# Dilated grouped attention with cached samples, gated recurrence and MLP block

A Trainium2 kernel in raw Bass, and a series of changes to it. Each change is traced through the code, then its result is given.

The kernel runs three phases, `prepare`, `attention` and `dense`, which reuse the same SBUF region from `phase_base`. `prepare` normalises the input, splits it into the high and low parts `act_hi` and `act_lo`, and builds the position-bias rows and prompt tables in DRAM with a one-hot matmul. `attention` lets every engine walk the same schedule of four heads by three dilation groups by nine slots. In it the tensor engine projects and forms logits and values, the scalar engine takes exponentials, the vector and pool engines normalise and merge the groups through their log-sums, and the sync queue loads and stores. Hand-overs within a phase are explicit semaphore counts, offset by `BUMP` in the last two phases, and `dense` streams split weights through double-buffered slots for the recurrence, MLP and gating products.

## The inputs

The reference program's inputs, by name, type and shape:

~~~text
x_prompt: float32 [1, 1024, 1024]
x_sample: float32 [8, 4, 1024]
p_prompt: float32 [1, 1, 1024, 256]
p_sample: float32 [1, 8, 4, 256]
cache_kv1: float32 [1, 8, 128, 2, 4, 128]
cache_kv2: float32 [1, 8, 512, 2, 4, 128]
cache_kv3: float32 [1, 8, 1024, 2, 4, 128]
state_conv: float32 [1, 8, 3, 1024]
state_lru: float32 [1, 8, 1024]
rel_bias: float32 [32, 12]
g_mix: float32 [1, 1024]
w_in: float32 [1, 1024, 8704]
g_q: float32 [1, 128]
g_k: float32 [1, 128]
w_oa: float32 [1, 512, 1024]
w_conv: float32 [1, 4, 1024]
b_conv: float32 [1, 1024]
w_rg_a: float32 [1, 16, 64, 64]
b_rg_a: float32 [1, 1024]
w_rg_i: float32 [1, 16, 64, 64]
b_rg_i: float32 [1, 1024]
lam: float32 [1, 1024]
w_ob: float32 [1, 1024, 1024]
w_o: float32 [1, 1024, 1024]
g_mlp: float32 [1, 1024]
w_up: float32 [1, 1024, 4096]
w_down: float32 [1, 4096, 1024]
g_ple: float32 [1, 1024]
w_ple_gate: float32 [1, 1024, 1024]
w_ple_in: float32 [1, 256, 1024]
~~~

## The kernel

This version passes the check below. Parts that the changes do not touch are left out, as marked.

~~~python
import math
from contextlib import ExitStack
import numpy as np
import concourse.bass as bass
from concourse import mybir
ALU = mybir.AluOpType
ACT = mybir.ActivationFunctionType
F32 = mybir.dt.float32
F32R = mybir.dt.float32r
AX_X = mybir.AxisListType.X
P = 128
D = 1024
KD = D // P
NP_ = 1024
DB, DS = 8, 4
NS = DB * DS
T = NP_ + NS
NCH = 3
CH = T // NCH
HD = 128
HG = 4
NG = 3
DIL = (1, 4, 16)
STRIDE = (1, 4, 8)
CK = (128, 128, 64)
CSLOT = (DB, NS, NS)
NT = NP_ // P
TL = NT
EPS = 1e-6
SCALE = HD ** -0.5
NEG = -1e30
BUCKETS = 32
MAXD = 2048
TOEP = 384
SB = DS + P
TB = TOEP + DS * SB
VEC = {"g_mix": 0, "g_mlp": 8, "g_ple": 16, "b_conv": 24, "b_a": 32, "b_i": 40, "lam": 48, "w_conv": 56}
NVEC = 88
BUMP = 16
PAIRS = 5
SLOTS = 9
# ... lines 42 to 47 left out
def bias_selection():
    sel = np.zeros((BUCKETS + 1, NG, TB), np.float32)
    for g, dil in enumerate(DIL):
        def fill(at, slot):
            if slot is None:
                sel[BUCKETS, g, at] = NEG
            else:
                sel[t5_bucket(dil * slot), g, at] = 1.0
        for j in range(TOEP):
            slot = 2 * P - 1 - j
            if g == 2:
                fill(j, slot // 2 if slot >= 0 and slot % 2 == 0 else None)
            else:
                fill(j, slot if 0 <= slot <= P else None)
        for t in range(DS):
            base = TOEP + t * SB
            for u in range(DS):
                seen = u <= t if g == 0 else u == t
                fill(base + u, t - u if seen else None)
            for c in range(P):
                slot = P + t - c if g == 0 else CK[g] - c
                fill(base + DS + c, slot if 0 < slot <= P else None)
    return sel
def build(nc, a):
    with ExitStack() as ctx:
        cursor = [16512]
        def alloc(name, shape, dt=F32):
            size = 4 * int(np.prod(shape[1:]))
            t = nc.alloc_sbuf_tensor_at(name, list(shape), dt, offset=cursor[0])
            cursor[0] += (size + 31) // 32 * 32
            return t
        ident_at = cursor[0]
        ident = alloc("ident", [P, P])
        ones = alloc("ones", [P, P])
        vec = alloc("vec", [P, NVEC])
        clam = alloc("clam", [P, KD])
        c_eps = alloc("c_eps", [P, 1])
        act_at = cursor[0]
        act_hi_flat = alloc("act_hi", [P, KD * T + P - NS], F32R)
        act_lo_flat = alloc("act_lo", [P, KD * T + P - NS], F32R)
        act_hi = act_hi_flat[:, 0:KD * T].rearrange("p (k t) -> p k t", t=T)
        act_lo = act_lo_flat[:, 0:KD * T].rearrange("p (k t) -> p k t", t=T)
        phase_base = cursor[0]
        def sem(name):
            return ctx.enter_context(nc.semaphore(name))
        def vcol(name, k):
            return vec[:, VEC[name] + k:VEC[name] + k + 1]
        bias_dram = nc.dram_tensor("bias_dram", (NG, HG, TB), F32, kind="Internal").ap()
        table_dram = nc.dram_tensor("table_dram", (NG, HG, P, TOEP), F32, kind="Internal").ap()
        lse_dram = nc.dram_tensor("lse_dram", (NG * SLOTS, P), F32, kind="Internal").ap()
        att_dram = nc.dram_tensor("att_dram", (HG + 1, P, T), F32, kind="Internal").ap()
        shared = dict(
            cursor=cursor, alloc=alloc, sem=sem, vcol=vcol, ident=ident, ident_at=ident_at, ones=ones, vec=vec, clam=clam,
            c_eps=c_eps, act_at=act_at, act_hi=act_hi, act_lo=act_lo, act_hi_flat=act_hi_flat, act_lo_flat=act_lo_flat,
            bias_dram=bias_dram, table_dram=table_dram, lse_dram=lse_dram, att_dram=att_dram)
        prepare(nc, ctx, a, shared)
        cursor[0] = phase_base
        attention(nc, ctx, a, shared)
        cursor[0] = phase_base
        dense(nc, ctx, a, shared)
def prepare(nc, ctx, a, shared):
    alloc, sem, ident, ones, vec, clam, c_eps = \
        shared["alloc"], shared["sem"], shared["ident"], shared["ones"], shared["vec"], shared["clam"], shared["c_eps"]
    act_hi, act_lo, vcol, bias_dram, table_dram = shared["act_hi"], shared["act_lo"], shared["vcol"], shared["bias_dram"], shared["table_dram"]
    table_stored = sem("table_stored")
    x = alloc("x_in", [P, KD, T])
    sq = alloc("x_sq", [P, 2, T])
    ssum = alloc("x_ssum", [P, T])
    rstd = alloc("x_rstd", [P, T])
    hbuf = alloc("x_h", [P, 2, T])
    sel = alloc("bias_sel", [BUCKETS + 1, NG, TB])
    relb = alloc("relb", [BUCKETS + 1, NG * HG])
    brow = alloc("bias_rows", [HG, NG, TB])
    lt = alloc("lam_tmp", [P, 6, KD])
    HTB = TB // 2
    x_loaded, sel_loaded = [sem(f"x_loaded{k}") for k in range(KD)], sem("sel_loaded")
    const_done, relb_done = sem("const_done"), sem("relb_done")
    sq_done, sum_done, tot_psum, root_done, rstd_done = (sem(n) for n in ("sq_done", "sum_done", "tot_psum", "root_done", "rstd_done"))
    h_done, hi_done, lo_done = sem("h_done"), sem("hi_done"), sem("lo_done")
    bias_psum, bias_copied, bias_stored = sem("bias_psum"), sem("bias_copied"), sem("bias_stored")
    lam_a, lam_v, pad_done = sem("lam_a"), sem("lam_v"), sem("pad_done")
    with nc.psum_tensor("prep_tot", [P, NCH, 512], F32) as tot, nc.psum_tensor("prep_bias", [P, 2, 512], F32) as pb, \
            nc.Block() as block:
        @block.sync
        def _(sp):
            for k in range(KD):
                sp.dma_start(x[:, k], a["x_t"][:, k]).then_inc(x_loaded[k], 16)
                if k == 0:
                    sp.dma_start(vec[:], a["vecs"]).then_inc(sel_loaded, 16)
                    sp.dma_start(sel[:], a["bias_sel"]).then_inc(sel_loaded, 16)
                    sp.dma_start(relb[0:BUCKETS, :], a["rel_bias"]).then_inc(sel_loaded, 16)
            for g in range(NG):
                sp.wait_ge(bias_copied, 2 * (g + 1))
                sp.dma_start(bias_dram[g], brow[:, g, :]).then_inc(bias_stored, 16)
            sp.wait_ge(bias_stored, 16 * NG)
            for g in range(NG):
                for h in range(HG):
                    row = bias_dram[g, h]
                    src = bass.AP(row.tensor, row.offset, [[0, P], [1, TOEP]])
                    sp.dma_start(table_dram[g, h], src).then_inc(table_stored, 16)
            sp.wait_ge(table_stored, 16 * NG * HG)
        @block.gpsimd
        def _(pool):
            for padded in (shared["act_hi_flat"], shared["act_lo_flat"]):
                pool.memset(padded[:, KD * T:].bitcast(F32), 0.0).then_inc(pad_done, 1)
            pool.memset(ident[:], 0.0).then_inc(const_done, 1)
            pool.memset(ones[:], 1.0).then_inc(const_done, 1)
            pool.memset(c_eps[:], EPS).then_inc(const_done, 1)
            pool.wait_ge(const_done, 3)
            pool.memset(relb[BUCKETS:BUCKETS + 1, :], 1.0).then_inc(relb_done, 1)
            pool.wait_ge(relb_done, 1)
            pool.affine_select(out=ident[:], in_=ident[:], compare_op=ALU.not_equal, fill=1.0, base=0,
                               pattern=[[-1, P]], channel_multiplier=1).then_inc(const_done, 1)
            for k in range(KD):
                pool.wait_ge(hi_done, k + 1)
                pool.tensor_tensor(act_lo[:, k], hbuf[:, k % 2], act_hi[:, k].bitcast(F32), ALU.subtract).then_inc(lo_done, 1)
        @block.scalar
        def _(act):
            act.wait_ge(sel_loaded, 16 * 3)
            act.activation(lt[:, 0], vec[:, VEC["lam"]:VEC["lam"] + KD], ACT.Abs).then_inc(lam_a, 1)
            act.wait_ge(lam_a, 1)
            act.activation(lt[:, 1], lt[:, 0], ACT.Exp, scale=-1.0).then_inc(lam_a, 1)
            for k in range(KD):
                act.wait_ge(x_loaded[k], 16)
                if k >= 2:
                    act.wait_ge(sum_done, k - 1)
                act.activation(sq[:, k % 2], x[:, k], ACT.Square).then_inc(sq_done, 1)
            act.wait_ge(const_done, 4)
            for c in range(NCH):
                act.wait_ge(tot_psum, c + 1)
                act.activation(rstd[:, c * CH:(c + 1) * CH], tot[:, c, 0:CH], ACT.Sqrt, bias=c_eps[:], scale=1.0 / D).then_inc(root_done, 1)
            for k in range(KD):
                act.wait_ge(h_done, k + 1)
                act.activation(act_hi[:, k], hbuf[:, k % 2], ACT.Copy).then_inc(hi_done, 1)
        @block.vector
        def _(dve):
            dve.wait_ge(lam_a, 2)
            n = [0]
            def chain(ins):
                n[0] += 1
                ins.then_inc(lam_v, 1)
                dve.wait_ge(lam_v, n[0])
            y, z, z2, acc = lt[:, 1], lt[:, 2], lt[:, 3], lt[:, 4]
            chain(dve.tensor_scalar(z2, y, 2.0, None, ALU.add))
            chain(dve.reciprocal(acc, z2))
            chain(dve.tensor_tensor(z, y, acc, ALU.mult))
            chain(dve.tensor_tensor(z2, z, z, ALU.mult))
            chain(dve.tensor_scalar(acc, z2, 1.0 / 17, 1.0 / 15, ALU.mult, ALU.add))
            for odd in (13, 11, 9, 7, 5, 3, 1):
                chain(dve.tensor_tensor(acc, acc, z2, ALU.mult))
                chain(dve.tensor_scalar(acc, acc, 1.0 / odd, None, ALU.add))
            chain(dve.tensor_tensor(acc, acc, z, ALU.mult))
            chain(dve.tensor_scalar(lt[:, 5], vec[:, VEC["lam"]:VEC["lam"] + KD], 0.0, 8.0, ALU.min, ALU.mult))
            chain(dve.tensor_scalar(acc, acc, -16.0, None, ALU.mult))
            chain(dve.tensor_tensor(clam[:], lt[:, 5], acc, ALU.add))
            for k in range(KD):
                dve.wait_ge(sq_done, k + 1)
                if k == 0:
                    dve.tensor_copy(ssum[:], sq[:, 0]).then_inc(sum_done, 1)
                else:
                    dve.wait_ge(sum_done, k)
                    dve.tensor_tensor(ssum[:], ssum[:], sq[:, k % 2], ALU.add).then_inc(sum_done, 1)
            for g in range(NG):
                for c in range(2):
                    dve.wait_ge(bias_psum, 2 * g + c + 1)
                    dve.tensor_copy(brow[:, g, c * HTB:(c + 1) * HTB], pb[0:HG, c, 0:HTB]).then_inc(bias_copied, 1)
            for c in range(NCH):
                dve.wait_ge(root_done, c + 1)
                dve.reciprocal(rstd[:, c * CH:(c + 1) * CH], rstd[:, c * CH:(c + 1) * CH]).then_inc(rstd_done, 1)
            dve.wait_ge(rstd_done, NCH)
            for k in range(KD):
                if k >= 2:
                    dve.wait_ge(lo_done, k - 1)
                dve.scalar_tensor_tensor(out=hbuf[:, k % 2], in0=x[:, k], scalar=vcol("g_mix", k), in1=rstd[:],
                                         op0=ALU.mult, op1=ALU.mult).then_inc(h_done, 1)
            dve.wait_ge(lo_done, KD)
        @block.tensor
        def _(pe):
            pe.wait_ge(const_done, 4)
            pe.wait_ge(relb_done, 1)
            pe.wait_ge(sel_loaded, 16 * 3)
            for g in range(NG):
                for c in range(2):
                    if g:
                        pe.wait_ge(bias_copied, 2 * g - 1 + c)
                    pe.matmul(pb[0:HG, c, 0:HTB], relb[:, HG * g:HG * (g + 1)], sel[:, g, c * HTB:(c + 1) * HTB],
                              start=True, stop=True).then_inc(bias_psum, 1)
            pe.wait_ge(sum_done, KD)
            for c in range(NCH):
                pe.matmul(tot[:, c, 0:CH], ones[:], ssum[:, c * CH:(c + 1) * CH], start=True, stop=True).then_inc(tot_psum, 1)
def attention(nc, ctx, a, shared):
    alloc, sem, ident = shared["alloc"], shared["sem"], shared["ident"]
    act_hi, act_lo, c_eps = shared["act_hi_flat"], shared["act_lo_flat"], shared["c_eps"]
    bias_dram, lse_dram, att_dram = shared["bias_dram"], shared["lse_dram"], shared["att_dram"]
    w_raw = alloc("qkv_raw", [P, KD, 3 * HD])
# ... lines 243 to 262 left out
    L = alloc("L", [P, 2, 2, 2 * P])
# ... lines 264 to 277 left out
    S = {}
    for n in ("w_loaded bias_loaded kc0_loaded kc1_loaded vc_loaded a_stored b_stored lse_stored e_loaded "
              "att_stored once init init2 whi wlo proj tok_copied sq_done eps_added stats normed qkt_psum qkt_ready "
              "s_psum newb max_done nmax_done exp_done rcp_done p_norm pt_psum pt_ready o_psum o_ready lt_ready "
              "kc_used lns lse_done lse_psum lse_copied o0_saved mx_a mxd sub ex prod den_a den rec comb_a comb_b "
              "comb").split():
        S[n] = sem("at_" + n)
    with nc.Block() as bump:
        @bump.sync
        def _(sp):
            for x in S.values():
                sp.sem_inc(x, BUMP)
    def tile_cols(src, k, g, i):
        if i == TL:
            return src[:, k * T + NP_:k * T + NP_ + P]
        pr = src[:, k * T:k * T + NP_]
        if g == 0:
            return pr[:, i * P:(i + 1) * P]
# ... lines 296 to 298 left out
    def rows(i):
        return P if i < TL else NS
    def token_order(t, g):
        pr = t[:, 0:NP_]
        return pr if g == 0 else pr.rearrange("p (r m) -> p m r", r=STRIDE[g])
    def group_order(t, g):
        pr = t[:, 0:NP_]
        return pr if g == 0 else pr.rearrange("p (m r) -> p r m", r=STRIDE[g])
    def shaped(t, g, order):
        pr = t[:, 0:NP_]
        if g == 0:
            return pr
        return pr.rearrange("p (m r) -> p m r", r=STRIDE[g]) if order == "token" else pr.rearrange("p (r m) -> p r m", r=STRIDE[g])
    A_DMAS = (2, 2, 2)
    BIAS_DMAS = (3, 3, 3)
    V_DMAS = (1, 2, 2)
    def total(per_group, j, g):
        return sum(per_group) * j + sum(per_group[:g + 1])
    def keys(g, u):
        prev = (g == 0 and u > 0) or (g == 1 and u % 2 == 1)
        return (u - 1, 2) if prev else (u, 1)
    def pair_units(p):
        return (2 * p, 2 * p + 1) if p < PAIRS - 1 else (TL,)
    def blocks(g, p):
        out = []
        for x, u in enumerate(pair_units(p)):
            first, n = keys(g, u)
            out += [(x, u, b, first + b, n) for b in range(n)]
        return out
    def following(j, g):
        return (j, g + 1) if g < 2 else (j + 1, 0)
# ... lines 330 to 341 left out
    def walk(eng, body):
        for i in range(SLOTS):
            body(None, (0, 0), i)
        with eng.Fori(0, HG - 1, 1) as j:
            for g in range(NG):
                for i in range(SLOTS):
                    body((j, g), following(j, g), i)
        for g in range(NG):
            for i in range(SLOTS):
                body((HG - 1, g), following(HG - 1, g) if g < 2 else None, i)
    with ExitStack() as pctx:
        def bank(n):
            return pctx.enter_context(nc.psum_tensor("at_" + n, [P, 512], F32))
        pj = [bank("proj0"), bank("proj1"), bank("proj2")]
        ptq, pS, pPT, pO, pX = bank("qkt"), bank("s"), bank("pt"), bank("o"), bank("x")
        pLT, pSS, pLSE = pX[:, 0:NS], pX[0:NS, P:2 * P + NS], pX[0:NG * SLOTS, 384:512]
        block = pctx.enter_context(nc.Block())
        @block.sync
        def _(sp):
# ... lines 361 to 364 left out
            def load_bias(j, g):
                sp.wait_ge(S["max_done"], BUMP + PAIRS * (3 * j + g))
                hd = bias_dram[g, j]
                table = shared["table_dram"][g, j]
                table = bass.AP(table.tensor, table.offset + P - 1, [[TOEP - 1, P], [1, 2 * P]])
                sp.dma_start(bias[:], table).then_inc(S["bias_loaded"], 16)
                row = bass.AP(hd.tensor, hd.offset + TOEP, [[0, DB], [SB, DS], [1, DS]])
                sp.dma_start(bias_n[:], row).then_inc(S["bias_loaded"], 16)
                row = bass.AP(hd.tensor, hd.offset + TOEP + DS, [[0, DB], [SB, DS], [1, P]])
                sp.dma_start(bias_s[:, NS:NS + P], row).then_inc(S["bias_loaded"], 16)
            def load_cache(j, g, i):
                s = 3 * j + g
                if i < 4:
                    n = CSLOT[g] // 4
                    sp.wait_ge(S["kc_used"], BUMP + 4 * s + i - 1)
                    sp.wait_ge(S["o_psum"], BUMP + PAIRS * s)
                    sp.dma_start(kc[:, i % 2, 0:n, 0:CK[g]], a[f"kc{g}"][j, :, n * i:n * (i + 1)]).then_inc(S[f"kc{i % 2}_loaded"], 16)
                if i == 3 and g:
                    sp.wait_ge(S["prod"], BUMP + 3 * (j + 1))
                    sp.wait_ge(S["den"], BUMP + j + 1)
                    sp.dma_start(vc2[0:CK[g]], a[f"vc{g}"][j, :, 16:32]).then_inc(S["vc_loaded"], 16)
                if i == 6:
                    sp.wait_ge(S["kc_used"], BUMP + 4 * (s + 1))
                    n = min(16, CSLOT[g])
                    sp.dma_start(vc[0:CK[g], 0:n], a[f"vc{g}"][j, :, 0:n]).then_inc(S["vc_loaded"], 16)
            def store_prompt_kv(j, g):
                q = 3 * j + g
                sp.wait_ge(S["normed"], BUMP + 9 * q + NT)
                kv = a[f"kv{g}_p"][:, :, j, :]
                for c, t in ((0, ktok), (1, v[g])):
                    if g == 0:
                        sp.dma_start(kv[:, c], t[:, NT - 1]).then_inc(S["a_stored"], 16)
                    elif g == 1:
# ... lines 398 to 401 left out
            def store_sample_kv(j, g):
                q = 3 * j + g
                sp.wait_ge(S["normed"], BUMP + 9 * q + SLOTS)
                for c, t in ((0, ktok), (1, v[g])):
                    sp.dma_start(a[f"kv{g}_s"][:, c, j, :], t[0:NS, TL]).then_inc(S["b_stored"], 16)
            def load_weights(ij):
                sp.wait_ge(S["lse_copied"], BUMP + ij + 1)
# ... lines 409 to 413 left out
            def body(cur, nxt, i):
                if nxt is not None and i == 0:
                    q = 3 * nxt[0] + nxt[1]
                    if not (type(nxt[0]) is int and nxt == (HG - 1, 2)):
# ... lines 418 to 442 left out
        def _(pool):
            pool.memset(m_all[:], 0.0).then_inc(S["init"], 1)
            pool.memset(power[:], -0.5).then_inc(S["init"], 1)
            pool.memset(eps_sum[:], HD * EPS).then_inc(S["init"], 1)
            pool.memset(s_all[:], 1.0).then_inc(S["init"], 1)
            for g in range(NG):
                pool.memset(o[g][:], 0.0).then_inc(S["init"], 1)
            pool.memset(L[:], 0.0).then_inc(S["init"], 1)
            pool.memset(ktok[:], 0.0).then_inc(S["init"], 1)
            def inverse_rms(n, i):
                r, sl = rows(i), i % 3
                pool.wait_ge(S["sq_done"], BUMP + n + 1)
                pool.tensor_tensor(ss[0:r, sl], ss[0:r, sl], eps_sum[0:r], ALU.add).then_inc(S["eps_added"], 1)
                pool.wait_ge(S["eps_added"], BUMP + n + 1)
                pool.tensor_tensor(ss[0:r, sl], ss[0:r, sl], power[0:r], ALU.pow).then_inc(S["stats"], 1)
            def less_max(ij, g):
                if g == 0:
                    pool.wait_ge(S["mxd"], BUMP + ij + 1)
                    pool.wait_ge(S["e_loaded"], BUMP + 16 * (3 * (ij + 1)))
                    pool.tensor_tensor(e[:, 0], e[:, 0], mx[:], ALU.subtract).then_inc(S["sub"], 1)
                else:
                    eg = shaped(e[:, g], g, "group")
                    pool.tensor_tensor(eg, eg, group_order(mx, g), ALU.subtract).then_inc(S["sub"], 1)
                    pool.tensor_tensor(e[:, g, NP_:T], e[:, g, NP_:T], mx[:, NP_:T], ALU.subtract).then_inc(S["sub"], 1)
            def weigh(ij, g):
                if g == 0:
                    pool.wait_ge(S["ex"], BUMP + ij + 1)
                    pool.wait_ge(S["o0_saved"], BUMP + ij + 1)
                dst = o0 if g == 0 else o[g]
                pool.tensor_tensor(dst[:], dst[:], e[:, g], ALU.mult).then_inc(S["prod"], 1)
            def body(cur, nxt, i):
                if nxt is not None:
                    inverse_rms(9 * (3 * nxt[0] + nxt[1]) + i, i)
                if cur is not None:
                    j, g = cur
                    if g == 0 and 4 <= i <= 6:
                        less_max(j, i - 4)
                    if g == 0 and 7 <= i:
                        weigh(j, i - 7)
                    if g == 1 and i == 0:
                        weigh(j, 2)
            pool.wait_ge(S["init"], BUMP + 9)
            walk(pool, body)
            for g in range(NG):
                less_max(HG, g)
            for g in range(NG):
                weigh(HG, g)
        @block.scalar
        def _(act):
            def split_hi(q):
                act.wait_ge(S["w_loaded"], BUMP + 16 * (q + 1))
                act.wait_ge(S["proj"], BUMP + 9 * q)
                for k in range(KD):
                    act.activation(w_hi[:, k], w_raw[:, k], ACT.Copy).then_inc(S["whi"], 1)
            def copy_qkt(tau, step, i):
                g, r = step[1], rows(i)
                q = 3 * step[0] + g
                act.wait_ge(S["qkt_psum"], BUMP + tau + 1)
                act.wait_ge(S["s_psum"], BUMP + PAIRS * (q - 2))
                act.wait_ge(S["kc_used"], BUMP + 4 * (q - 2))
# ... lines 503 to 510 left out
            def exps(j, g, p):
                s = 3 * j + g
                act.wait_ge(S["nmax_done"], BUMP + PAIRS * s + p + 1)
                for x, u in enumerate(pair_units(p)):
                    r = rows(u)
                    n = keys(g, u)[1] * P if u < TL else NS + CK[g]
                    l = L[0:r, p % 2, x, 0:n]
                    col = g * SLOTS + u
# ... lines 519 to 539 left out
            def weights(ij):
                act.wait_ge(S["sub"], BUMP + 5 * (ij + 1))
                act.activation(e[:], e[:], ACT.Exp).then_inc(S["ex"], 1)
            def body(cur, nxt, i):
# ... lines 544 to 570 left out
        def _(dve):
            def split_lo(q):
                dve.wait_ge(S["proj"], BUMP + 9 * q)
                for k in range(KD):
                    dve.wait_ge(S["whi"], BUMP + 8 * q + k + 1)
                    dve.tensor_tensor(w_lo[:, k], w_raw[:, k], w_hi[:, k].bitcast(F32), ALU.subtract).then_inc(S["wlo"], 1)
            def scale_probs(j, g, p):
                n = PAIRS * (3 * j + g) + p
# ... lines 579 to 645 left out
            def lse_rows(ij):
                dve.wait_ge(S["lns"], BUMP + ij + 1)
                dve.tensor_tensor(lse[:], lse[:], m_all[:], ALU.add).then_inc(S["lse_done"], 1)
                dve.wait_ge(S["lse_psum"], BUMP + ij + 1)
                dve.wait_ge(S["lse_stored"], BUMP + 16 * ij)
                dve.tensor_copy(lse_row[:], pLSE).then_inc(S["lse_copied"], 1)
            def over_groups(op, ij, first, second):
                for g, done in ((1, first), (2, second)):
                    src = e[:, 0] if g == 1 else mx
                    dve.tensor_tensor(shaped(mx, g, "token"), shaped(src, g, "token"), token_order(e[:, g], g), op)
                    dve.tensor_tensor(mx[:, NP_:T], src[:, NP_:T], e[:, g, NP_:T], op).then_inc(S[done], 1)
                    if done == first:
                        dve.wait_ge(S[first], BUMP + ij + 1)
            def max_lse(ij):
                dve.wait_ge(S["e_loaded"], BUMP + 16 * (3 * (ij + 1)))
                over_groups(ALU.max, ij, "mx_a", "mxd")
            def denominators(ij):
                dve.wait_ge(S["ex"], BUMP + ij + 1)
                over_groups(ALU.add, ij, "den_a", "den")
                dve.wait_ge(S["den"], BUMP + ij + 1)
            def invert(ij, c):
                dve.reciprocal(mx[:, c * CH:(c + 1) * CH], mx[:, c * CH:(c + 1) * CH]).then_inc(S["rec"], 1)
            def combine(ij, part):
                if part == 0:
# ... lines 670 to 672 left out
                dve.tensor_tensor(shaped(o0, g, "token"), shaped(o0, g, "token"), token_order(o[g], g), ALU.add)
                dve.tensor_tensor(o0[:, NP_:T], o0[:, NP_:T], o[g][:, NP_:T], ALU.add).then_inc(S[done], 1)
                dve.wait_ge(S[done], BUMP + ij + 1)
                if part == 1:
                    dve.tensor_tensor(o0[:], o0[:], mx[:], ALU.mult).then_inc(S["comb"], 1)
            def body(cur, nxt, i):
                if nxt is not None and i == 0:
                    split_lo(3 * nxt[0] + nxt[1])
                if cur is not None and 0 <= i - 3 < PAIRS:
                    scale_probs(*cur, i - 3)
                lag = lagging(cur, nxt, i, 1)
# ... lines 684 to 687 left out
                if cur is not None:
# ... lines 689 to 692 left out
                    j, g = cur
                    if g == 0 and i == 1:
                        lse_rows(j)
                    if g == 0 and i == 3:
                        max_lse(j)
                    if g == 0 and i == 8:
                        denominators(j)
                        invert(j, 0)
                    if g == 1 and i < 2:
                        invert(j, i + 1)
                    if g == 1 and i in (2, 3):
                        combine(j, i - 2)
            dve.wait_ge(S["init"], BUMP + 9)
            dve.wait_ge(S["once"], BUMP + 16 * 3)
            dve.tensor_scalar(gq[:], gq[:], SCALE * HD ** 0.5, None, ALU.mult).then_inc(S["init2"], 1)
            dve.tensor_scalar(gk[:], gk[:], HD ** 0.5, None, ALU.mult).then_inc(S["init2"], 1)
            dve.wait_ge(S["init2"], BUMP + 2)
            walk(dve, body)
            lse_rows(HG)
            max_lse(HG)
            denominators(HG)
            for c in range(NCH):
                invert(HG, c)
            combine(HG, 0)
            combine(HG, 1)
        @block.tensor
        def _(pe):
            pe.wait_ge(S["init"], BUMP + 9)
            def project(step, i):
                q, g = 3 * step[0] + step[1], step[1]
                n = 9 * q + i
                pe.wait_ge(S["tok_copied"], BUMP + n - 2)
                first = True
                for k in range(KD):
                    if i == 0:
                        pe.wait_ge(S["wlo"], BUMP + 8 * q + k + 1)
                    for x, w in ((act_lo, w_hi), (act_hi, w_hi), (act_hi, w_lo)):
                        last = k == KD - 1 and w is w_lo
                        ins = pe.matmul(pj[i % 3][:, 0:3 * HD], tile_cols(x, k, g, i), w[:, k], start=first, stop=last)
                        first = False
# ... lines 733 to 779 left out
            def values(j, g, p):
# ... lines 781 to 783 left out
                if p == PAIRS - 1:
                    pe.wait_ge(S["vc_loaded"], BUMP + 16 * total(V_DMAS, j, g))
                    pe.matmul(pO[:, 0:NS], v[g][0:NS, TL], pt[0:NS, 1, 0:NS], start=True, stop=False, skip_group_check=True)
                    w = NS // CSLOT[g]
# ... lines 788 to 818 left out
def dense(nc, ctx, a, shared):
# ... lines 820 to 823 left out
    X = alloc("x_res", [P, KD, T])
# ... lines 825 to 831 left out
    G = [alloc(f"tmp{n}", [P, T]) for n in range(4)]
    assert cursor[0] <= 229344, cursor[0]
    Z = nc.alloc_sbuf_tensor_at("z", [P, KD, T], F32, offset=b_lo_at)
    at = [b_hi_at]
    def sub(name, shape, dt=F32):
        t = nc.alloc_sbuf_tensor_at(name, shape, dt, offset=at[0])
        at[0] += (4 * int(np.prod(shape[1:])) + 31) // 32 * 32
# ... lines 839 to 858 left out
    AO, LRU, BO, WO, MLP, PIN, GT = range(7)
    N0 = [0, 16, 32, 48, 56, 120, 122]
    T0 = [0, 16, 48, 64, 72, 136, 144]
    FB = 4
    PKD = 2
    S = {}
# ... lines 865 to 875 left out
        def _(sp):
            for x in S.values():
                sp.sem_inc(x, BUMP)
    ps = [ctx.enter_context(nc.psum_tensor(f"d_ps{s}", [P, NCH, 512], F32)) for s in range(2)]
    tot = ctx.enter_context(nc.psum_tensor("d_tot", [P, 2, 512], F32))
    block = ctx.enter_context(nc.Block())
    def out3(s):
        return ps[s][:, :, 0:CH]
    def c3(ap):
        return ap.rearrange("p (c t) -> p c t", c=NCH)
# ... lines 886 to 890 left out
    def _(sp):
        def load_w(n, slot, nth):
            sp.wait_ge(S["whi"], BUMP + n - 1)
            sp.wait_ge(S["wlo"], BUMP + n - 1)
            sp.dma_start(w_raw[:, slot], a["w_stream"][nth].rearrange("p (k c) -> p k c", k=KD)).then_inc(S[f"w{slot}_loaded"], 16)
        def load_oa(m):
            sp.wait_ge(S["whi"], BUMP + 2 * m)
# ... lines 898 to 957 left out
    def _(pe):
        def product(s, n, slot, hi, lo, free, nk=KD, k0=0, ready=None):
            pe.wait_ge(S["wlo"], BUMP + n + 1)
            pe.wait_ge(S[f"ev{s}"], BUMP + free)
            for k in range(nk):
                if ready is not None:
                    pe.wait_ge(S[ready[0]], BUMP + ready[1] + k + 1)
                for w, x in ((w_hi, lo), (w_hi, hi), (w_lo, hi)):
                    for c in range(NCH):
                        ins = pe.matmul(ps[s][:, c, 0:CH], w[:, slot, k0 + k], x[:, k, c * CH:(c + 1) * CH],
                                        start=k == 0 and x is lo, stop=k == nk - 1 and w is w_lo)
            ins.then_inc(S["mm"], 1)
        def column_sums(r):
            pe.wait_ge(S["ssq"], BUMP + KD * (r + 1))
            for c in range(NCH):
                pe.wait_ge(S["root"], BUMP + NCH * r + max(c - 1, 0))
                pe.matmul(tot[:, c % 2, 0:CH], ones[:], G[1][:, c * CH:(c + 1) * CH], start=True, stop=True).then_inc(S["tot"], 1)
        with pe.Fori(0, KD, 1) as m:
            product(0, 2 * m, 0, act_hi, act_lo, m)
            product(1, 2 * m + 1, 1, b_hi, b_lo, m, nk=HG, ready=("att_lo", 0))
        with pe.Fori(0, KD, 1) as m:
            for s in range(2):
                product(s, N0[LRU] + 2 * m + s, s, act_hi, act_lo, T0[LRU] // 2 + 2 * m)
            pe.wait_ge(S["xc_lo"], BUMP + m + 1)
            pe.wait_ge(S["glo"], BUMP + m + 1)
            for s in range(2):
                pe.wait_ge(S[f"ev{s}"], BUMP + T0[LRU] // 2 + 2 * m + 1)
                for w, x in ((g_hi, xc_lo), (g_hi, xc_hi), (g_lo, xc_hi)):
                    for c in range(NCH):
                        ins = pe.matmul(ps[s][:, c, 0:CH], w[:, s], x[:, c * CH:(c + 1) * CH],
                                        start=x is xc_lo, stop=w is g_lo)
                ins.then_inc(S["mm"], 1)
        with pe.Fori(0, KD, 1) as m:
            product(0, N0[BO] + 2 * m, 0, act_hi, act_lo, T0[BO] // 2 + m)
            product(1, N0[BO] + 2 * m + 1, 1, b_hi, b_lo, T0[BO] // 2 + m, ready=("z_lo", 0))
        for m in range(KD):
            product(m % 2, N0[WO] + m, m % 2, act_hi, act_lo, (T0[WO] + m) // 2, ready=("u_lo", 0))
        column_sums(0)
        with pe.Fori(0, FB, 1) as kb:
            for i in range(2 * KD):
                hi, lo, ready = (b_hi, b_lo, ("b_lo", 0)) if i < KD else (act_hi, act_lo, ("hid_lo", KD * kb))
                product(i % 2, N0[MLP] + 16 * kb + i, i % 2, hi, lo, T0[MLP] // 2 + 8 * kb + i // 2, ready=ready)
        for i in range(KD):
            product(i % 2, N0[PIN] + i // 4, i // 4, p_hi, p_lo, (T0[PIN] + i) // 2, nk=PKD, k0=PKD * (i % 4),
                    ready=("p_lo", 0))
        for m in range(KD):
            if m == 1:
                column_sums(1)
            product(m % 2, N0[GT] + m, m % 2, b_hi, b_lo, (T0[GT] + m) // 2, ready=("b_lo", KD))
    def walk(eng, split, step):
        split(0, 0, 0)
        step("attention", 0, 0)
        with eng.Fori(0, KD, 1) as m:
            split(m, 1, T0[AO] + 2 * m, HG)
            step("gate_a", m, 0)
            split(m + 1, 0, T0[AO] + 2 * m + 1)
            step("merge_a", m, 0)
        step("lru_start", 0, 0)
        with eng.Fori(0, KD // 2, 1) as x:
            for y in range(2):
                m = 2 * x + y
                split(N0[LRU] // 2 + m, 1, T0[LRU] + 4 * m)
                step("xb", m, y, x)
                split(N0[LRU] // 2 + m + 1, 0, T0[LRU] + 4 * m + 1)
                step("yb", m, y, x)
                step("lru", m, y, x)
        step("z_split", 0, 0)
        with eng.Fori(0, KD, 1) as m:
            split(N0[BO] // 2 + m, 1, T0[BO] + 2 * m)
            step("gate_b", m, 0)
            split(N0[BO] // 2 + m + 1, 0, T0[BO] + 2 * m + 1)
            step("merge_b", m, 0)
        step("u_split", 0, 0)
        for m in range(KD):
            split((N0[WO] + m + 1) // 2, (m + 1) % 2, T0[WO] + m)
            step("wo", m, m)
        step("rms", 0, 0)
        with eng.Fori(0, FB, 1) as kb:
            for i in range(2 * KD):
                split(N0[MLP] // 2 + 8 * kb + (i + 1) // 2, (i + 1) % 2, T0[MLP] + 16 * kb + i)
                step("up" if i < KD else "down", kb, i)
        step("p_split", 0, 0)
        split(N0[PIN] // 2, 1, T0[PIN])
        for m in range(KD):
            if m == KD // 2:
                split(N0[GT] // 2, 0, T0[PIN] + m)
            step("pin", m, m)
            step("norm2", m, m)
        step("rms", 1, 1)
        for m in range(KD):
            if m < KD - 1:
                split((N0[GT] + m + 1) // 2, (m + 1) % 2, T0[GT] + m)
            step("gate_p", m, m)
    @block.scalar
    def _(act):
# ... lines 1053 to 1059 left out
        def squares(m, r):
            act.wait_ge(S["ssq"], BUMP + KD * r + m)
            act.activation(G[0][:], X[:, m], ACT.Square).then_inc(S["sqr"], 1)
            act.activation(b_hi[:, m], X[:, m], ACT.Copy, scale=vcol("g_ple" if r else "g_mlp", m)).then_inc(S["b_hi"], 1)
        def step(name, m, y, x=None):
            if name == "attention":
# ... lines 1066 to 1074 left out
            elif name == "xb":
# ... lines 1076 to 1084 left out
                act.activation(xcat[:, 3 + 2 * CH:3 + NP_], ps[0][:, 2, 0:NP_ - 2 * CH], ACT.Copy)
                act.activation(xcat_s[:, :, 3:3 + DS], seq(ps[0][:, 2, NP_ - 2 * CH:CH]), ACT.Copy).then_inc(S["ev0"], 1)
                act.wait_ge(S["ev0"], BUMP + T0[LRU] // 2 + 2 * m + 1)
                act.wait_ge(S[f"st{y}_stored"], BUMP + 16 * x)
# ... lines 1089 to 1134 left out
            elif name == "up":
                act.wait_ge(S["hid"], BUMP + KD * m + y + 1)
                act.activation(act_hi[:, y], G[2 * (y % 2)][:], ACT.Copy).then_inc(S["hid_hi"], 1)
            elif name == "p_split":
                for k in range(PKD):
# ... lines 1140 to 1149 left out
    def _(pool):
        def split(x, s, after, nk=KD):
            pool.wait_ge(S["whi"], BUMP + 2 * x + s + 1)
            pool.tensor_tensor(w_lo[:, s, 0:nk], w_raw[:, s, 0:nk], w_hi[:, s, 0:nk].bitcast(F32), ALU.subtract).then_inc(S["wlo"], 1)
        def step(name, m, y, x=None):
            if name == "lru_start":
                pool.wait_ge(S["mm"], BUMP + T0[LRU])
                pool.memset(xcat[:, 0:3], 0.0).then_inc(S["init"], 1)
            elif name == "xb":
                pool.wait_ge(S["ghi"], BUMP + m + 1)
                pool.tensor_tensor(g_lo[:], g_raw[:], g_hi[:].bitcast(F32), ALU.subtract).then_inc(S["glo"], 1)
            elif name == "yb":
                pool.wait_ge(S["xc_hi"], BUMP + m + 1)
                pool.tensor_tensor(xc_lo[:], xc[:], xc_hi[:].bitcast(F32), ALU.subtract).then_inc(S["xc_lo"], 1)
            elif name == "lru":
                pool.wait_ge(S["ev1"], BUMP + T0[LRU] // 2 + 2 * m + 2)
                pool.tensor_tensor(ri[:], ri[:], xc[:], ALU.mult).then_inc(S["ix"], 1)
            elif name in ("wo", "norm2"):
                r = 1 if name == "norm2" else 0
                pool.wait_ge(S["sqr"], BUMP + KD * r + m + 1)
                pool.wait_ge(S["ssq"], BUMP + KD * r + m)
                if m == 0:
                    pool.wait_ge(S["tot"], BUMP + NCH * r)
                    pool.tensor_copy(G[1][:], G[0][:]).then_inc(S["ssq"], 1)
                else:
                    pool.tensor_tensor(G[1][:], G[1][:], G[0][:], ALU.add).then_inc(S["ssq"], 1)
            elif name == "up":
                pool.wait_ge(S["hid_hi"], BUMP + KD * m + y + 1)
                g = G[2 * (y % 2)]
                pool.tensor_tensor(act_lo[:, y], g[:], act_hi[:, y].bitcast(F32), ALU.subtract).then_inc(S["hid_lo"], 1)
        walk(pool, split, step)
    @block.vector
    def _(dve):
        def lo_part(name, n, dst, src, hi, hi_ready):
            for k in range(n):
                dve.wait_ge(S[hi_ready], BUMP + k + 1)
                dve.tensor_tensor(dst[:, k], src[:, k], hi[:, k].bitcast(F32), ALU.subtract).then_inc(S[name], 1)
        def scaled_lo(m, r):
            dve.wait_ge(S["b_hi"], BUMP + KD * r + m + 1)
            dve.scalar_tensor_tensor(out=b_lo[:, m], in0=X[:, m], scalar=vcol("g_ple" if r else "g_mlp", m),
                                     in1=b_hi[:, m].bitcast(F32), op0=ALU.mult, op1=ALU.subtract).then_inc(S["b_lo"], 1)
        def step(name, m, y, x=None):
            if name == "attention":
                for j in range(HG):
                    dve.wait_ge(S["att_hi"], BUMP + j + 1)
                    dve.tensor_tensor(b_lo[:, j], G[j][:], b_hi[:, j].bitcast(F32), ALU.subtract).then_inc(S["att_lo"], 1)
            elif name == "merge_a":
                dve.wait_ge(S["ev0"], BUMP + T0[AO] // 2 + m + 1)
                dve.wait_ge(S["mm"], BUMP + T0[AO] + 2 * m + 1 + 1)
                dve.tensor_tensor(c3(X[:, m]), c3(G[0][:]), out3(1), ALU.mult).then_inc(S["ev1"], 1)
            elif name == "xb":
# ... lines 1201 to 1206 left out
                dve.tensor_scalar(xc[:, 0:NP_], xcat[:, 0:NP_], w[:, 0:1], prm[:, y, 0:1], ALU.mult, ALU.add)
                dve.tensor_scalar(seq(xc[:, NP_:T]), xcat_s[:, :, 0:DS], w[:, 0:1], prm[:, y, 0:1], ALU.mult, ALU.add).then_inc(S["cv"], 1)
                for j in range(1, 4):
                    dve.wait_ge(S["cv"], BUMP + 4 * m + j)
                    dve.scalar_tensor_tensor(out=xc[:, 0:NP_], in0=xcat[:, j:j + NP_], scalar=w[:, j:j + 1], in1=xc[:, 0:NP_],
                                             op0=ALU.mult, op1=ALU.add)
                    dve.scalar_tensor_tensor(out=seq(xc[:, NP_:T]), in0=xcat_s[:, :, j:j + DS], scalar=w[:, j:j + 1],
                                             in1=seq(xc[:, NP_:T]), op0=ALU.mult, op1=ALU.add).then_inc(S["cv"], 1)
            elif name == "lru":
                was = T0[LRU] // 2 + 2 * m + 1
# ... lines 1217 to 1242 left out
                dve.tensor_copy(so[:, y, 27:28], G[1][:, NP_ - 1:NP_])
                dve.tensor_copy(so[:, y, 28:36], seq(G[1][:, NP_:T])[:, :, DS - 1]).then_inc(S["save"], 1)
            elif name == "z_split":
                lo_part("z_lo", KD, b_lo, Z, b_hi, "z_hi")
# ... lines 1247 to 1264 left out
            elif name == "rms":
                for c in range(NCH):
                    dve.wait_ge(S["root"], BUMP + NCH * m + c + 1)
                    r = G[3][:, c * CH:(c + 1) * CH]
                    dve.reciprocal(r, r).then_inc(S["rstd"], 1)
                dve.wait_ge(S["rstd"], BUMP + NCH * (m + 1))
            elif name == "up":
                s, g = y % 2, G[2 * (y % 2)]
# ... lines 1273 to 1344 left out
def kernel(**inputs):
# ... lines 1346 to 1353 left out
    a = {n: nc.dram_tensor(n, x.shape, mybir.dt.from_np(x.dtype), kind="ExternalInput").ap() for n, x in arrays.items()}
    for n, shape in outs.items():
        a[n] = nc.dram_tensor(n, shape, F32, kind="ExternalOutput").ap()
# ... lines 1357 to 1365 left out
~~~

## The check

Each version is built for the chip and then run in the instruction-level simulator with its race detector on. The run must end, and the outputs must be finite and agree with the reference within bounds. A version can fail by a data race (a PSUM bank conflict among them), a semaphore race, a deadlock, NaN or inf, wrong values, a read of memory that it has not written, or a refusal by the build. The simulator fills memory that was never written with NaN and refuses most reads of bytes that still belong to an earlier tile.

## Change 1, to the kernel above

~~~diff
--- before.py
+++ after.py
@@ -65,7 +65,10 @@
                 seen = u <= t if g == 0 else u == t
                 fill(base + u, t - u if seen else None)
             for c in range(P):
-                slot = P + t - c if g == 0 else CK[g] - c
+                if g == 2:
+                    slot = CK[g] // 2 - c % (CK[g] // 2) if c // (CK[g] // 2) == t % 2 else 0
+                else:
+                    slot = P + t - c if g == 0 else CK[g] - c
                 fill(base + DS + c, slot if 0 < slot <= P else None)
     return sel
 def build(nc, a):
~~~

For group 2, `bias_selection` now computes the cached-column slot from `c % (CK[g] // 2)`, and only in the half of the columns that matches `t % 2`. Two things are to be checked: whether the slot filled at each column `c` is the distance of the key that `kc2` holds there, and whether the columns left at `NEG` for each `t` are only those that token must not attend to.

In this kernel `CK[2]` is 64 and `CSLOT[2]` is `NS` = 32. `load_cache` brings four batches of n = 8 slots, `0:CK[g]` wide: 32 slots of 64 keys, and `w = NS // CSLOT[g]` is 1, so each sample token owns a slot. The replaced `CK[g] - c` numbers those keys 64 down to 1. The new line works with `CK[g] // 2` = 32. For even `t`, columns 0..31 get 32 - c, so keys at distances 64..33 receive the biases of 32..1. For odd `t`, columns 32..63 get 32 - (c - 32) = 64 - c, which agrees.

The other columns get slot 0, which fails `0 < slot <= P`, so `fill` writes `NEG`. For even `t` that covers columns 32..63, distances 32..1; for odd `t`, columns 0..31, distances 64..33. All are keys of the token's own slot.

`bias_s` carries that -1e30 to the sample logits, so each sample token loses 32 of its 64 cached keys in group 2. The prompt tables read only the first `TOEP` entries and stay right; the attention of the sample tokens does not.

Verdict: it gives wrong values.

Result: the version gave wrong values.

~~~text
output 0 (1, 1024, 1024): relative error 3.347e-06 (under 2e-2 is asked for); farthest at (0, 794, 929): 1.0107455253601074 for 1.0109272003173828
output 1 (8, 4, 1024): relative error 1.940e-01 (under 2e-2 is asked for); farthest at (2, 0, 503): 4.208822727203369 for 7.546293258666992
output 2 (1, 1, 128, 2, 4, 128): relative error 1.451e-06 (under 2e-2 is asked for); farthest at (0, 0, 57, 1, 1, 24): -3.1802167892456055 for -3.1802356243133545
output 3 (1, 1, 512, 2, 4, 128): relative error 1.649e-06 (under 2e-2 is asked for); farthest at (0, 0, 302, 1, 0, 107): -3.8175265789031982 for -3.8175525665283203
output 4 (1, 1, 1024, 2, 4, 128): relative error 1.668e-06 (under 2e-2 is asked for); farthest at (0, 0, 982, 1, 0, 89): 4.134976387023926 for 4.135003089904785
[cut]
~~~

## Change 2, to the kernel above

This one passes the check and is taken as given; later changes start from it.

~~~diff
--- before.py
+++ after.py
@@ -22,8 +22,8 @@
 NG = 3
 DIL = (1, 4, 16)
 STRIDE = (1, 4, 8)
-CK = (128, 128, 64)
-CSLOT = (DB, NS, NS)
+CK = (128, 128, 128)
+CSLOT = (DB, NS, NS // 2)
 NT = NP_ // P
 TL = NT
 EPS = 1e-6
@@ -65,7 +65,10 @@
                 seen = u <= t if g == 0 else u == t
                 fill(base + u, t - u if seen else None)
             for c in range(P):
-                slot = P + t - c if g == 0 else CK[g] - c
+                if g == 2:
+                    slot = CK[g] // 2 - c % (CK[g] // 2) if c // (CK[g] // 2) == t % 2 else 0
+                else:
+                    slot = P + t - c if g == 0 else CK[g] - c
                 fill(base + DS + c, slot if 0 < slot <= P else None)
     return sel
 def build(nc, a):
@@ -123,7 +126,7 @@
     x_loaded, sel_loaded = [sem(f"x_loaded{k}") for k in range(KD)], sem("sel_loaded")
     const_done, relb_done = sem("const_done"), sem("relb_done")
     sq_done, sum_done, tot_psum, root_done, rstd_done = (sem(n) for n in ("sq_done", "sum_done", "tot_psum", "root_done", "rstd_done"))
-    h_done, hi_done, lo_done = sem("h_done"), sem("hi_done"), sem("lo_done")
+    h_done, hi_done, lo_done, lo_odd_done = sem("h_done"), sem("hi_done"), sem("lo_done"), sem("lo_odd_done")
     bias_psum, bias_copied, bias_stored = sem("bias_psum"), sem("bias_copied"), sem("bias_stored")
     lam_a, lam_v, pad_done = sem("lam_a"), sem("lam_v"), sem("pad_done")
     with nc.psum_tensor("prep_tot", [P, NCH, 512], F32) as tot, nc.psum_tensor("prep_bias", [P, 2, 512], F32) as pb, \
@@ -158,7 +161,7 @@
             pool.wait_ge(relb_done, 1)
             pool.affine_select(out=ident[:], in_=ident[:], compare_op=ALU.not_equal, fill=1.0, base=0,
                                pattern=[[-1, P]], channel_multiplier=1).then_inc(const_done, 1)
-            for k in range(KD):
+            for k in range(0, KD, 2):
                 pool.wait_ge(hi_done, k + 1)
                 pool.tensor_tensor(act_lo[:, k], hbuf[:, k % 2], act_hi[:, k].bitcast(F32), ALU.subtract).then_inc(lo_done, 1)
         @block.scalar
@@ -215,12 +218,19 @@
                 dve.wait_ge(root_done, c + 1)
                 dve.reciprocal(rstd[:, c * CH:(c + 1) * CH], rstd[:, c * CH:(c + 1) * CH]).then_inc(rstd_done, 1)
             dve.wait_ge(rstd_done, NCH)
-            for k in range(KD):
-                if k >= 2:
-                    dve.wait_ge(lo_done, k - 1)
-                dve.scalar_tensor_tensor(out=hbuf[:, k % 2], in0=x[:, k], scalar=vcol("g_mix", k), in1=rstd[:],
-                                         op0=ALU.mult, op1=ALU.mult).then_inc(h_done, 1)
-            dve.wait_ge(lo_done, KD)
+            for k in range(KD + 1):
+                if k < KD:
+                    if k >= 2 and k % 2 == 0:
+                        dve.wait_ge(lo_done, k // 2)
+                    if k >= 2 and k % 2 == 1:
+                        dve.wait_ge(lo_odd_done, k // 2)
+                    dve.scalar_tensor_tensor(out=hbuf[:, k % 2], in0=x[:, k], scalar=vcol("g_mix", k), in1=rstd[:],
+                                             op0=ALU.mult, op1=ALU.mult).then_inc(h_done, 1)
+                if k and k % 2 == 0:
+                    dve.wait_ge(hi_done, k)
+                    dve.tensor_tensor(act_lo[:, k - 1], hbuf[:, 1], act_hi[:, k - 1].bitcast(F32), ALU.subtract).then_inc(lo_odd_done, 1)
+            dve.wait_ge(lo_done, KD // 2)
+            dve.wait_ge(lo_odd_done, KD // 2)
         @block.tensor
         def _(pe):
             pe.wait_ge(const_done, 4)
@@ -311,7 +321,7 @@
         return pr.rearrange("p (m r) -> p m r", r=STRIDE[g]) if order == "token" else pr.rearrange("p (r m) -> p r m", r=STRIDE[g])
     A_DMAS = (2, 2, 2)
     BIAS_DMAS = (3, 3, 3)
-    V_DMAS = (1, 2, 2)
+    V_DMAS = (1, 2, 1)
     def total(per_group, j, g):
         return sum(per_group) * j + sum(per_group[:g + 1])
     def keys(g, u):
@@ -379,7 +389,7 @@
                     sp.wait_ge(S["kc_used"], BUMP + 4 * s + i - 1)
                     sp.wait_ge(S["o_psum"], BUMP + PAIRS * s)
                     sp.dma_start(kc[:, i % 2, 0:n, 0:CK[g]], a[f"kc{g}"][j, :, n * i:n * (i + 1)]).then_inc(S[f"kc{i % 2}_loaded"], 16)
-                if i == 3 and g:
+                if i == 3 and CSLOT[g] > 16:
                     sp.wait_ge(S["prod"], BUMP + 3 * (j + 1))
                     sp.wait_ge(S["den"], BUMP + j + 1)
                     sp.dma_start(vc2[0:CK[g]], a[f"vc{g}"][j, :, 16:32]).then_inc(S["vc_loaded"], 16)
~~~

## Change 3, on top of change 2

~~~diff
--- before.py
+++ after.py
@@ -494,8 +494,6 @@
             pool.wait_ge(S["init"], BUMP + 9)
             walk(pool, body)
             for g in range(NG):
-                less_max(HG, g)
-            for g in range(NG):
                 weigh(HG, g)
         @block.scalar
         def _(act):
@@ -720,6 +718,12 @@
             walk(dve, body)
             lse_rows(HG)
             max_lse(HG)
+            dve.wait_ge(S["mxd"], BUMP + HG + 1)
+            dve.tensor_tensor(e[:, 0], e[:, 0], mx[:], ALU.subtract).then_inc(S["sub"], 1)
+            for g in (1, 2):
+                eg = shaped(e[:, g], g, "group")
+                dve.tensor_tensor(eg, eg, group_order(mx, g), ALU.subtract).then_inc(S["sub"], 1)
+                dve.tensor_tensor(e[:, g, NP_:T], e[:, g, NP_:T], mx[:, NP_:T], ALU.subtract).then_inc(S["sub"], 1)
             denominators(HG)
             for c in range(NCH):
                 invert(HG, c)
~~~

The final head's subtraction of `mx` from `e` moves from `less_max` on the pool engine to inline vector instructions between `max_lse(HG)` and `denominators(HG)`. Two things are to be checked: whether every subtraction reads the finished `mx` before `denominators` overwrites it, and whether `sub` reaches the count that `weights(HG)` waits for only after all of `e` is updated.

`max_lse(HG)` ends with group 2's two `ALU.max` instructions, and the second raises `mxd`, once per `ij`. `dve.wait_ge(S["mxd"], BUMP + HG + 1)` therefore waits for the fifth. The prompt part of `mx` is written one vector instruction earlier. The Trainium skill, page "VectorE: DVE Perf Modes", says that a semaphore or one intervening vector instruction removes a stale same-engine read; both stand here. `denominators(HG)` then opens with a wait for `ex` at `BUMP + HG + 1`, and `weights` raises `ex` only after its wait on `sub`. So `mx` is overwritten after all the subtractions have read it.

In the walk the pool engine runs `less_max` for j = 0..3, 1 + 2 + 2 increments each: 20. The inline code adds one for `e[:, 0]` and two each for groups 1 and 2: 5, covering every column. `weights(HG)` wants `BUMP + 25`. The inline five cannot arrive early, because `denominators(3)` inside the walk waited for `ex` at `BUMP + 4`, which needs `sub` at `BUMP + 20`. The full count means all of `e` is updated.

Verdict: it passes the check.

Result: the version passed the check.

## Change 4, on top of change 2

~~~diff
--- before.py
+++ after.py
@@ -493,8 +493,6 @@
                         weigh(j, 2)
             pool.wait_ge(S["init"], BUMP + 9)
             walk(pool, body)
-            for g in range(NG):
-                less_max(HG, g)
             for g in range(NG):
                 weigh(HG, g)
         @block.scalar
~~~

The change removes the pool engine's `less_max(HG, g)` calls after the walk, leaving the `weigh(HG, g)` calls there. Two things are to be checked: whether `sub` still reaches `BUMP + 5 * (HG + 1)`, the count that `weights` waits for when called with `HG`, and whether `e` has had `mx` subtracted before the last head's exponential reads it.

`less_max` is what raises `sub`: once for g = 0 and twice each for g = 1 and g = 2, 5 per head. In `walk` the first `SLOTS` passes have `cur` as None, the `Fori` gives j = 0, 1, 2 and the tail j = 3. `body` calls `less_max(j, i - 4)` for `g == 0 and 4 <= i <= 6`, so the pool engine adds 4 × 5 = 20. `weights(HG)` waits for `BUMP + 5 * (HG + 1)`, which is 25 above `BUMP`. The deleted calls held the other five.

They also held the last subtraction of `mx` from `e`, so `e` is left unreduced. That second fault is never reached, because the wait on `sub` stands ahead of `act.activation(e[:], e[:], ACT.Exp)`.

With the scalar engine held there, `ex` stays at `BUMP + 4`. The vector engine leaves `max_lse(HG)` and stops in `denominators(HG)`, wanting `BUMP + 5`; the pool engine stops at the same count in `weigh(HG, 0)`, with only multiplications behind it. Both wait for the scalar engine, and it waits for increments that nobody will make: a deadlock.

Verdict: it deadlocks.

Result: the version deadlocked.

~~~text
DeadlockException: Deadlock detected!
simulate(): machine quiescent with 13 timeline(s) still parked — deadlock:
  The program has branches, so an instruction said to be still to come may never run.
  Core 0: ACT is stuck at I-2127 (Activation, kernel.py:550): at_sub (Sem170) is 36 and must be >= 41. Everything found on this core that adds to it has run; SP I-406 (EventSemaphore) is the last in program order.
  Core 0: DVE is stuck at I-3424 (TensorTensor, kernel.py:663): at_ex (Sem171) is 20 and must be >= 21. ACT I-2127 (Activation, kernel.py:550) would add 1, but ACT is stuck at it.
  Core 0: PE is stuck at I-6019 (EventSemaphore, just after kernel.py:807): barrier_Pool_Activation_PE_DVE_SP_release
~~~
